# A change to a kernel

A Trainium2 kernel in raw Bass. Each change is traced through the code before it is run; then its result is given, and at the end why.

## The inputs

From the reference program:

~~~python
D_MODEL = 1024
BATCH = 1
SEQ = 256
DEPTH = 2
POOL_WINDOWS = (2, 4, 8, 16)
POOL_GROUPS = len(POOL_WINDOWS)
POOL_GROUP_DIM = D_MODEL // POOL_GROUPS
POOL_WIDTH = POOL_GROUPS * POOL_GROUP_DIM
ATTN_GROUPS = ((128, 1), (512, 4), (2048, 16))
HEADS_PER_GROUP = 4
N_HEADS = HEADS_PER_GROUP * len(ATTN_GROUPS)
HEAD_DIM = D_MODEL // 8
ATTN_WIDTH = N_HEADS * HEAD_DIM
ATTN_OUT = HEADS_PER_GROUP * HEAD_DIM
Q_BLOCK = 64
NEG_INF = -1e30
N_BUCKETS = 32
MAX_DISTANCE = 1024
D_FF = ((8 * D_MODEL // 3 + 255) // 256) * 256
CONV_WIDTH = 3
EPS = 1e-6
SPLITS = [int(s) for s in np.cumsum([POOL_WIDTH, ATTN_WIDTH, ATTN_WIDTH, ATTN_WIDTH, D_MODEL])]
IN_WIDTH = POOL_WIDTH + 3 * ATTN_WIDTH + 2 * D_MODEL
N_EVEN = (DEPTH + 1) // 2
N_ODD = DEPTH // 2
HGRN_DIM = D_MODEL // 2
HGRN_HEAD_DIM = 128
HGRN_HEADS = HGRN_DIM // HGRN_HEAD_DIM
HGRN_CHUNK = 64
S5_DIM = D_MODEL - HGRN_DIM
S5_GROUP = 16
S5_GROUPS = S5_DIM // S5_GROUP
S5_STATE = 64
S5_DT_MIN = 1e-3
def setup_inputs(seed=0):
    out = dict(first_inputs(seed))
    for name, value in second_inputs(seed + 1).items():
        if name != "x":
            out[name + "_2"] = value
    return out
def setup_inputs(seed=0):
    import zlib
    import numpy as np
    out = dict(_drawn_inputs(seed))
    spreads = {}
    factors = {'pool_scale': 2.943,
     'conv_b': 5.437,
     'norm_mix_g_2': 2.71,
     'norm_ffn_g_2': 2.87,
     'final_norm_g_2': 8.29,
     'hgrn_norm_g_2': 6.321,
     's5_a_re_2': 64.0,
     's5_a_im_2': 32.088,
     's5_log_dt_2': 31.768,
     's5_b_re_2': 43.904,
     's5_b_im_2': 45.08,
     's5_c_re_2': 44.056,
     's5_c_im_2': 44.656,
     's5_b_glu_2': 8.0,
     'mla_q_norm_g_2': 8.0,
     'mla_kv_norm_g_2': 8.0,
     'ffn_conv_b_2': 4.167}
    for name, (base, spread) in spreads.items():
        noise = np.random.default_rng([zlib.crc32(name.encode()), seed]).standard_normal(out[name].shape)
        drawn = base * np.exp(spread * noise) if base else spread * noise
        out[name] = __import__('jax').numpy.asarray(drawn.astype(out[name].dtype))
    for name, factor in factors.items():
        out[name] = (out[name] * factor).astype(out[name].dtype)
    return out
~~~

## The kernel

This version passes the check below. Parts that the changes do not touch are left out, as marked.

~~~python
from contextlib import ExitStack
import concourse.bass as bass
from concourse import mybir
import numpy as np
F32 = mybir.dt.float32
F32R = mybir.dt.float32r
I32 = mybir.dt.int32
ACT = mybir.ActivationFunctionType
ALU = mybir.AluOpType
AX = mybir.AxisListType
P = 128
S = 256
ST = S // P
D = 1024
DC = D // P
DH = 128
SLOTS = 4
# ... lines 18 to 21 left out
BUCKETS, MAX_DISTANCE = 32, 1024
TAB = 2 * S - 1
FF = 2816
# ... lines 25 to 30 left out
RAW = 4
SPL = 3
BANK = 512
SG, SP_ = 32, 64
SC = SG * SP_ // P
# ... lines 36 to 38 left out
T5 = 4
# ... lines 40 to 46 left out
class Block:
    def __init__(self, kind, n, ncol, kc, tiles, banks, start=True, stop=True, halves=False, fixed=None):
        self.kind, self.n, self.ncol, self.kc, self.tiles, self.banks = kind, n, ncol, kc, tiles, banks
        self.halves, self.fixed = halves, fixed
        self.start, self.stop, self.used = start, stop, kc * ncol
def ftiles(cols, kc, x0=0):
    return [(t * S, "f", [(c, x0 + c) for c in range(kc)], t * P, P, 0) for t in range(cols // P)]
# ... lines 54 to 57 left out
def make_plan():
    plan = []
    def ffn(n):
        for j in range(PAIRS):
            plan.append(Block("up_a", n, 256, DC, htiles(256, DC), 2, halves=True))
            plan.append(Block("up_g", n, 256, DC, htiles(256, DC), 2, halves=True))
        for j in range(4):
            for k, (c0, kc) in enumerate(((0, 8), (8, 8), (16, 6))):
                plan.append(Block("down", n, 256, kc, htiles(256, kc, c0), 2, k == 0, k == 2, True))
    for layer in range(2):
        for kind in "vqkug":
# ... lines 69 to 77 left out
        plan += [Block("wb", layer, 512, 4, ftiles(512, 4), 2) for _ in range(2)]
# ... lines 79 to 91 stand in the diff
    uk = [Block("uk", 0, 512, 2, ftiles(512, 2), 2) for _ in range(2)]
# ... lines 93 to 96 left out
    out, last, bank = 0, [0] * 8, 0
# ... lines 98 to 103 left out
        bank = bank if b.fixed is None else b.fixed
        b.bank = bank
# ... lines 106 to 111 left out
PLAN = make_plan()
# ... lines 113 to 115 left out
def last(kind, n=0):
    return max(i for i, b in enumerate(PLAN) if b.kind == kind and b.n == n)
def first(kind, n=0):
    return next(i for i, b in enumerate(PLAN) if b.kind == kind and b.n == n)
def at(kind, j, n=0):
# ... lines 121 to 133 left out
CCOL, NCONST = {}, 0
# ... lines 135 to 137 left out
class Side:
    def __init__(self, eng, own):
        self.eng, self.own, self.given, self.taken, self.last = eng, own, {}, {}, None
    def give(self, ins, sem=None):
        sem = sem or self.own
        ins.then_inc(sem, 1)
        self.given[sem.name] = self.given.get(sem.name, 0) + 1
        self.last = (sem, self.given[sem.name])
        return ins
    def take(self, sem, events=1):
        self.taken[sem.name] = self.taken.get(sem.name, 0) + events
        self.eng.wait_ge(sem, self.taken[sem.name])
    def settle(self):
        self.eng.wait_ge(*self.last)
def two_blocks_kernel(nc, a):
    ctx = ExitStack()
    with ctx:
        base = [(nc.sbuf_base + 31) // 32 * 32]
        def region(size):
            at = base[0]
            base[0] += size
            return at
        def tile(name, at, shape, dt=F32):
            return nc.alloc_sbuf_tensor_at(name, shape, dt, offset=at)
        K = 1024
# ... lines 163 to 168 left out
        x_hi, x_lo = x_two[:, :, 0, :], x_two[:, :, 1, :]
        at_tmp = region(8 * K)
        tmp = tile("tmp", at_tmp, [P, DC, S])
        r_bm, r_hid, r_gate, r_att = region(24 * K), region(45568), region(16 * K), region(14 * K)
        par = tile("par", region(NPAR * 4 + 31 & ~31), [P, NPAR])
        cst = tile("cst", region(NCONST * 4 + 31 & ~31), [P, NCONST])
        ones = tile("ones", region(512), [P, P])
        small = tile("small", region(256), [P, 64])
        rstd = tile("rstd", region(2080), [P, 2 * S + 2])
        gg = tile("gg", region(32), [P, DC])
# ... lines 179 to 185 stand in the diff
        kt = tile("kt", r_hid + 12 * K, [P, HEADS, S])
# ... lines 187 to 203 left out
        xb_two = tile("xb_two", r_gate, [P, DC, 2, S], F32R)
# ... lines 205 to 214 stand in the diff
        es = tile("es", r_att + 4 * K, [P, SC, NK])
# ... lines 216 to 220 left out
        fe, key, qb, cum, dd, eb, enb, v2, sgate, smask = (
            tile(n, r_hid + 4 * K * j, [P, 4 * S]) for j, n in enumerate(names))
        up = tile("up", r_hid + 40 * K, [P, 4, T5, NK])
        am = tile("am", r_att + 8 * K, [P, 8, P])
        ket = tile("ket", r_bm + 4 * K, [P, 8, P])
# ... lines 226 to 243 left out
        tab = tile("tab", r_gate, [P, 2, SLOTS, TAB + 1])
# ... lines 245 to 250 stand in the diff
        G = ctx.enter_context(nc.psum_tensor("gemm", [P, 4 * BANK], F32))
        A = ctx.enter_context(nc.psum_tensor("aux", [P, 4 * BANK], F32))
        ident = cst[:, CCOL["ident"]:CCOL["ident"] + P]
# ... lines 254 to 260 left out
        mx, nm, sums, rs = small[:, 28:29], small[:, 29:30], small[:, 30:31], small[:, 31:32]
        m_mx, m_nm, m_sums, m_rs = ([small[:, 48 + 4 * n + 2 * k:50 + 4 * n + 2 * k] for k in range(2)] for n in range(4))
        def vec(name, c):
            return par[:, COL[name] + c:COL[name] + c + 1]
        def out_banks(b):
            at = (b.bank % 4) * BANK
            return (G if b.bank < 4 else A)[:, at:at + b.banks * BANK]
# ... lines 268 to 272 left out
        def sem(name):
            return ctx.enter_context(nc.semaphore(name))
        x_in, par_in, cst_in = sem("x_in"), sem("par_in"), sem("cst_in")
        s5_in, s5b_in, pos_in, hot_in, s5c_in = sem("s5_in"), sem("s5b_in"), sem("pos_in"), sem("hot_in"), sem("s5c_in")
        relb_in, bm_in = sem("relb_in"), sem("bm_in")
        tab_out = [sem(f"tab_out{j}") for j in range(GROUPS)]
        raw_in = [sem(f"raw_in{j}") for j in range(RAW)]
        out_done = sem("out_done")
        w_hi_ready, w_lo_ready = sem("w_hi_ready"), sem("w_lo_ready")
        mm_done = sem("mm_done")
        read_out = sem("read_out")
        act_own, dve_own, pool_own = sem("act_own"), sem("dve_own"), sem("pool_own")
        ones_ready = sem("ones_ready")
        x_f32, x_hi_ready, x_ready = sem("x_f32"), sem("x_hi_ready"), sem("x_ready")
        pair_squared, sums_ready = sem("pair_squared"), sem("sums_ready")
        sq_ready, ms_ready, rms_ready = sem("sq_ready"), sem("ms_ready"), sem("rms_ready")
# ... lines 289 to 298 left out
        conv_mid, conv_done, act_ready, act_scaled, y_hi, y_ready = (
# ... lines 300 to 307 stand in the diff
        rden_ready, lbd_ready, lbe_ready = sem("rden_ready"), sem("lbd_ready"), sem("lbe_ready")
        f_ready, ln_ready, cum_ready, eb_ready, qd_ready = (sem("f_ready"), sem("ln_ready"), sem("cum_ready"),
                                                            sem("eb_ready"), sem("qd_ready"))
        att_ready, am_ready, ket_psum, ket_ready = sem("att_ready"), sem("am_ready"), sem("ket_psum"), sem("ket_ready")
# ... lines 312 to 320 left out
        def _(sp):
            def load(dst, src, s):
                sp.dma_start(dst, src).then_inc(s, 16)
            load(h[:, :, :], a["x"].rearrange("(c p) s -> p c s", p=P), x_in)
            load(par[:, :], a["params"], par_in)
            def weights(i):
                b = PLAN[i]
                if i >= RAW:
                    sp.wait_ge(mm_done, i - RAW + 1)
# ... lines 330 to 339 left out
            def store_table(g):
                sp.wait_ge(tab_copied, g + 1)
                load(tab_dram[g * SLOTS:(g + 1) * SLOTS].rearrange("h p n -> p h n"), tab[:, g % 2, :, :], tab_out[g])
            def load_bias(s):
                if s == 0:
                    for s_ in tab_out:
                        sp.wait_ge(s_, 16)
                    sp.wait_ge(s5_kept, 1)
                for q in range(ST):
                    src = bass.AP(tab_dram.tensor, s * P * (TAB + 1) + S - 1 - q * P,
                                  [[TAB, P], [SLOTS * P * (TAB + 1), GROUPS], [1, S]])
                    load(bm[:, q, s, :].rearrange("p (g n) -> p g n", g=GROUPS), src, bm_in)
            for i in range(RAW, N):
                weights(i)
                if i in (8, 10, 12):
# ... lines 355 to 364 stand in the diff
                load(out[:, 2 * j:2 * j + 2, :], tmp[:, 2 * j:2 * j + 2, :], out_done)
            sp.wait_ge(out_done, 4 * 16)
# ... lines 367 to 373 stand in the diff
                pe.wait_ge(w_lo_ready, i + 1)
                if b.freed:
                    pe.wait_ge(read_out, b.freed)
                todo = dict(chunks_at)
                mm = None
# ... lines 379 to 381 left out
                for part in parts:
                    for at, (off, kind, pairs, c0, n, t) in enumerate(b.tiles):
                        o = (b.bank * BANK if b.banks else 0) + off
                        for k in part:
# ... lines 386 to 394 left out
                            else:
                                out = dst[:, o:o + n]
                                tok = slice(t * P, (t + 1) * P)
                                two = [(hi[:, xc, tok], wh[:, wc, c0:c0 + n]), (hi[:, xc, tok], wl[:, wc, c0:c0 + n]),
                                       (lo[:, xc, tok], wh[:, wc, c0:c0 + n])]
# ... lines 400 to 405 stand in the diff
                wh = w_hi[i % SPL][:, 0:b.used].rearrange("p (c n) -> p c n", c=b.kc)
                wl = w_lo[i % RAW][:, 0:b.used].rearrange("p (c n) -> p c n", c=b.kc)
                pe.wait_ge(w_lo_ready, i + 1)
                if b.freed:
                    pe.wait_ge(read_out, b.freed)
# ... lines 411 to 428 left out
            def mean_square(chunks, outs):
                me.take(sq_ready)
                mm = None
                for cs, o in zip(chunks, outs):
                    for k, c in enumerate(cs):
                        mm = pe.matmul(A[:, o:o + S], ones[:, :], tmp[:, c, :], start=k == 0, stop=k == len(cs) - 1,
                                       skip_group_check=True)
                me.give(mm, ms_ready)
# ... lines 437 to 453 left out
            def ffn(n, between=()):
# ... lines 455 to 461 left out
                for j in range(12):
                    wait = {0: {0: (y_ready, 4)}, 1: {8: (y_ready, 4)}, 2: {16: (y_ready, 3)}}.get(j, ())
# ... lines 464 to 500 left out
            def mixer(layer):
# ... lines 502 to 535 left out
                for j in range(4):
# ... lines 537 to 567 stand in the diff
            i = first("eu")
# ... lines 569 to 589 left out
            def s5_from_inputs():
                me.take(bu_read)
                for g in range(4):
                    for d in range(T5):
                        pe.matmul(A[:, g * S + d * NK:(g + 1) * S], s5_k[:, g, d, :, :], up[:, g, 0:T5 - d, :],
# ... lines 595 to 601 stand in the diff
                        o = g * S + c * NK
                        for part in range(2):
                            for q in range(4):
                                m = pe.matmul(A[32 * q:32 * q + 32, o + 1:o + NK], s5_cw[:, part, 4 * g + q, c, :],
                                              s5_t[2 * part][:, 4 * g + q, 0:NK - 1], start=False, stop=part == 1,
                                              skip_group_check=True, tile_position=(0, 32 * q))
# ... lines 608 to 622 left out
            def chunk_state(n):
                if n == 0:
                    me.take(ket_ready)
                    pe.wait_ge(read_out, PLAN[first("ei") + 1].out)
# ... lines 627 to 633 left out
            def chunk_outputs():
                me.take(st_ready, 2)
                m = None
                for c in range(4):
                    for t in range(ST):
# ... lines 639 to 641 left out
                        for n in range(2 * t, 2 * t + 2):
                            if n:
                                oo = o + (n % 2) * CH
# ... lines 645 to 655 stand in the diff
            gemm(i + 4, x_hi, x_lo)
            s5_from_inputs()
# ... lines 658 to 675 stand in the diff
                m = None
                for c in cs:
                    m = pe.matmul(A[:, o:o + S], ones[:, :], sqm[:, c, :], start=c == cs[0], stop=c == cs[-1],
                                  skip_group_check=True)
# ... lines 680 to 688 left out
            def turned_q(j):
                pe.wait_ge(read_out, PLAN[at("uq", j)].out)
# ... lines 691 to 699 left out
            pe.wait_ge(read_out, PLAN[first("mp") + 1].out)
# ... lines 701 to 785 left out
        def _(act):
# ... lines 787 to 795 left out
            def split_next(i):
                split(i + SPL)
# ... lines 798 to 800 left out
            def hi(dst, src, scale=1.0):
                me.take(x_f32)
                me.give(act.activation(dst, src, ACT.Copy, scale=scale), x_hi_ready)
            def root(outs):
                me.take(ms_ready)
                for k, (dst, off, width, count_) in enumerate(outs):
                    ins = act.activation(dst, A[:, off:off + width], ACT.Sqrt, bias=eps, scale=1.0 / count_)
                me.give(ins, rms_ready)
            def feed(j, g, xh=x_hi, x=h, sq=tmp):
                for c in (2 * j, 2 * j + 1):
                    ins = act.activation(xh[:, c, :], x[:, c, :], ACT.Copy, scale=g(c))
                me.give(ins, x_hi_ready)
                me.give(act.activation(sq[:, 2 * j:2 * j + 2, :], x[:, 2 * j:2 * j + 2, :], ACT.Square), pair_squared)
            def named(name):
                return lambda c: vec(name, c)
            def feed_after(i, g, xh=x_hi, step=1, then=lambda k: None):
                for j in range(4):
                    for k in range(step - 1):
                        split_next(i + step * j + k)
                        then(step * j + k)
                    act.wait_ge(read_out, PLAN[i + step * j + step - 1].out)
                    feed(j, g, xh)
                    split_next(i + step * j + step - 1)
                    then(step * j + step - 1)
# ... lines 825 to 868 left out
            def mixer(layer):
# ... lines 870 to 896 left out
                act.wait_ge(mm_done, ip + 1)
# ... lines 898 to 940 left out
# ... lines 941 to 952 stand in the diff
                    ins = act.activation(sq2[:, c, :], h[:, c, :], ACT.Square, scale=vec("norm_f", c))
                me.give(ins, sq_ready)
# ... lines 955 to 963 stand in the diff
# ... lines 964 to 976 left out
            def sigmoid_in(j):
                act.wait_ge(gate_in, 19 + j)
                me.give(act.activation(sgate[:, j * BANK:(j + 1) * BANK], fe[:, j * BANK:(j + 1) * BANK], ACT.Tanh,
                                       scale=0.5), gate_ready)
# ... lines 981 to 990 left out
# ... lines 991 to 1024 stand in the diff
            root([(rstd[:, 0:S], 0, S, D)])
            def latents(j, cs, name, c0):
                act.wait_ge(read_out, PLAN[i + j].out)
# ... lines 1028 to 1060 left out
            for j in range(4):
                act.wait_ge(read_out, PLAN[i + j].out)
# ... lines 1063 to 1065 left out
            def squares(i):
                for j in range(4):
                    split_all(i + 3 * j, 3)
                    act.wait_ge(read_out, PLAN[i + 3 * j + 2].out)
# ... lines 1070 to 1073 left out
        def _(v):
# ... lines 1075 to 1083 left out
            def split_next(i):
                split(i + SPL)
            def lo(dst, src, hi_, scale=1.0):
                me.take(x_hi_ready)
                me.give(v.scalar_tensor_tensor(out=dst, in0=src, scalar=scale, in1=hi_.bitcast(F32), op0=ALU.mult,
                                               op1=ALU.subtract), x_ready)
# ... lines 1090 to 1092 left out
            def feed(j, g, xh=x_hi, xl=x_lo, x=h):
                me.take(x_hi_ready)
                for c in (2 * j, 2 * j + 1):
                    ins = v.scalar_tensor_tensor(out=xl[:, c, :], in0=x[:, c, :], scalar=g(c), in1=xh[:, c, :].bitcast(F32),
                                                 op0=ALU.mult, op1=ALU.subtract)
                me.give(ins, x_ready)
            def named(name):
                return lambda c: vec(name, c)
            def add_feed(i, g, xh=x_hi, xl=x_lo, step=1, then=lambda k: None):
                for j in range(4):
                    for k in range(step - 1):
                        split_next(i + step * j + k)
                        then(step * j + k)
                    add_h(i + step * j + step - 1, j)
                    me.settle()
                    if g is not None:
                        feed(j, g, xh, xl)
                    split_next(i + step * j + step - 1)
            def root(width=S):
                me.take(rms_ready)
                me.give(v.reciprocal(rstd[:, 0:width], rstd[:, 0:width]), rstd_ready)
                me.settle()
            def by_token(dst, i, chunks=2, r=0):
                scale = rstd[:, r:r + S].rearrange("p (o s) -> p o s", o=1).to_broadcast([P, chunks, S])
                me.give(v.tensor_tensor(dst, scale, psum(i)[:, 0:chunks * S].rearrange("p (c s) -> p c s", c=chunks),
                                        ALU.mult), read_out)
# ... lines 1119 to 1339 left out
            mixer(0)
# ... lines 1341 to 1347 stand in the diff
                me.settle()
                for q in range(4):
                    rows = slice(32 * q, 32 * q + 32)
# ... lines 1351 to 1355 left out
            me.give(v.reciprocal(rf[:, :], rf[:, :]))
# ... lines 1357 to 1362 stand in the diff
            me.give(v.reciprocal(rstd[:, 0:S], rstd[:, 0:S]))
# ... lines 1364 to 1377 left out
            def values(j):
                p = psum(i + 6 + j)
                for t in range(ST):
                    ins = v.tensor_scalar(v24[:, t, j * S:(j + 1) * S], p[:, t * S:(t + 1) * S], rstd[:, S + t:S + t + 1],
# ... lines 1382 to 1388 stand in the diff
                me.take(gate_ready)
                g = sgate[:, j * BANK:(j + 1) * BANK]
                gated(g, g, fe[:, j * BANK:(j + 1) * BANK])
            def chunk_state(n):
# ... lines 1393 to 1425 left out
            def s5_rotate_back():
# ... lines 1427 to 1433 left out
                me.give(v.tensor_tensor(t3, t2, es_, ALU.mult))
# ... lines 1435 to 1441 stand in the diff
            split_next(i + 1)
# ... lines 1443 to 1457 left out
            me.settle()
# ... lines 1459 to 1464 stand in the diff
            values(0)
# ... lines 1466 to 1468 left out
            v.tensor_tensor(enb[:, :], enb[:, :], key[:, :], ALU.mult)
# ... lines 1470 to 1475 stand in the diff
            for r in (0, CH):
                ins = v.copy_predicated(am[r:r + CH, :, r:r + CH],
# ... lines 1478 to 1517 stand in the diff
            root()
# ... lines 1519 to 1640 left out
        def _(g):
# ... lines 1642 to 1645 left out
            def sum_squares(between=()):
                me.take(pair_squared)
                for j in range(1, 4):
                    if between:
                        between[j - 1]()
                    me.take(pair_squared)
                    tt(tmp[:, 0:2, :], tmp[:, 0:2, :], tmp[:, 2 * j:2 * j + 2, :], ALU.add, sums_ready if j == 3 else None)
# ... lines 1653 to 1689 left out
            def by_group(x):
                return x.rearrange("p (g q) n -> p g q n", q=4)
            def wide(x):
                return by_group(x.rearrange("p (t o) -> p t o", o=1).to_broadcast([P, SC, 32]))
            def half(out, a, x, b, y, op, extra, signal=None):
# ... lines 1695 to 1721 stand in the diff
                g.memset(es[:, :, 0:1], 0.0)
# ... lines 1723 to 1754 left out
            for layer in range(2):
# ... lines 1756 to 1758 left out
                    sum_squares()
# ... lines 1760 to 1765 stand in the diff
                    for k in range(j + 1):
                        step = 1 << k
                        length -= step
                        dst = pool_w[k % 2]
# ... lines 1770 to 1774 left out
                    if j == 0:
                        g.wait_ge(mm_done, first("v", layer) + 2)
                    for c in range(2):
                        me.give(g.tensor_tensor(tmp[:, 2 * j + c, :], src[:, c, o:o + S], inv_count(j), ALU.mult))
# ... lines 1779 to 1794 stand in the diff
# ... lines 1795 to 1813 left out
    half = BUCKETS // 2
# ... lines 1815 to 1849 left out
def _weights(a):
# ... lines 1851 to 1859 left out
    for b in PLAN:
# ... lines 1861 to 1866 left out
        elif b.kind in base:
# ... lines 1868 to 1876 left out
        elif b.kind in even:
            w = e_in[:, even[b.kind] + j * 256:even[b.kind] + (j + 1) * 256]
# ... lines 1879 to 1886 stand in the diff
            two = uq[:, 2 * j:2 * j + 2]
            w = np.concatenate([two[:, 0, :128], two[:, 1, :128], two[:, 0, 128:], two[:, 1, 128:]], axis=1)
        elif b.kind in ("uk", "uv"):
# ... lines 1890 to 1893 left out
        elif b.kind in ("up_a", "up_g"):
# ... lines 1895 to 1919 left out
    s5_b = np.zeros((P, 2, SC, 32), np.float32)
    s5_c = np.zeros((P, 2, SC, 32), np.float32)
# ... lines 1922 to 1926 left out
    s5_d = np.zeros((P, 4, T5, 32), np.float32)
# ... lines 1928 to 1946 left out
~~~

## The check

Each version is built for the chip and then run in the instruction-level simulator with its race detector on. The run must end, and the outputs must be finite and agree with the reference within bounds. A version can fail by a data race, a semaphore race, a deadlock, NaN or inf, wrong values, a read of memory that it has not written, or a refusal by the build. The simulator fills memory that was never written with NaN and refuses most reads of bytes that still belong to an earlier tile.

## Change 1, to the kernel above

~~~diff
--- before.py
+++ after.py
@@ -79,13 +79,13 @@
         plan += [Block("wa", layer, 256, DC, ftiles(256, DC), 1) for _ in range(4)]
         plan += [Block("wo", layer, 256, DC, ftiles(256, DC), 1) for _ in range(4)]
         ffn(layer)
-    for kind in ("eu", "eu", "ef", "ef", "eq", "eq", "ei", "ei", "eg", "glu", "eg"):
+    for kind in ("eu", "eu", "ef", "ef", "eq", "eq", "ei", "ei", "eg", "eg", "glu"):
         if kind == "glu":
             plan.append(Block("glu", 0, 512, 4, ftiles(512, 4, 4), 2))
         else:
             plan.append(Block(kind, 0, 256, DC, ttiles(256, DC) if kind == "ei" else ftiles(256, DC), 1))
-    plan += [Block("eo", 0, 512, 4, ftiles(512, 4, 4), 2, True, False, fixed=2 * j) for j in range(2)]
-    plan += [Block("eo", 0, 256, 4, ftiles(256, 4), 1, False, True, fixed=j) for j in range(4)]
+    plan += [Block("eo", 0, 512, 4, ftiles(512, 4, 4 if j < 2 else 0), 2, j < 2, j >= 2, fixed=2 * (j % 2))
+             for j in range(4)]
     ffn(2)
     plan += [Block("mp", 0, 256, DC, ftiles(256, DC), 1) for _ in range(3)]
     uq = [Block("uq", 0, 384, 3, ftiles(384, 3, 3), 2) for _ in range(4)]
@@ -179,7 +179,7 @@
         cos_r = tile("cos_r", region(K), [P, 1, S])
         sin_r = tile("sin_r", region(K), [P, 1, S])
         s5_st = tile("s5_st", region(512), [P, 8, SC])
-        s5_c = tile("s5_c", region(4 * K), [P, 2, SC, 32])
+        s5_bc = tile("s5_bc", region(4 * K), [P, 2, SC, 32])
         assert base[0] <= nc.sbuf_usable_end, base[0]
         bm = tile("bm", r_bm, [P, ST, SLOTS, GROUPS * S])
         qt = tile("qt", r_hid, [P, HEADS, S])
@@ -205,10 +205,9 @@
         xb_hi, xb_lo = xb_two[:, :, 0, :], xb_two[:, :, 1, :]
         s5_v = tile("s5_v", r_bm, [P, 2, 4, T5, 4, 32])
         s5_w = s5_v.rearrange("p r g c q n -> p r g c (q n)")
-        s5_b = tile("s5_b", r_bm + 16 * K, [P, 2, SC, 32])
         s5_d = tile("s5_d", r_bm + 20 * K, [P, 4, T5, 32])
         s5_k = tile("s5_k", r_bm + 16 * K, [P, 4, T5, 4, 32])
-        s5_vtmp = tile("s5_vtmp", r_bm + 22 * K, [P, SC, 32])
+        s5_made = tile("s5_made", r_gate, [P, 2, 4, T5, 4, 32])
         s5_cw = tile("s5_cw", r_gate, [P, 2, SC, T5, 32])
         s5_tmp = tile("s5_tmp", r_att + 12 * K, [P, SC, 32])
         ec = tile("ec", r_att, [P, SC, NK])
@@ -245,6 +244,8 @@
         hot = tile("hot", r_att + 2 * K, [BUCKETS + 1, GROUPS * (TAB + 1)])
         relb = tile("relb", r_att + 8 * K, [BUCKETS + 1, HEADS])
         assert 7 * NB <= 24 * K and 13 * K + 3 * NB <= 24 * K
+        v_dram = nc.dram_tensor("s5_inputs", (P, 2 * SC * T5 * 32), F32, kind="Internal").ap()
+        cw_dram = nc.dram_tensor("s5_outputs", (P, 2 * SC * T5 * 32), F32, kind="Internal").ap()
         tab_dram = nc.dram_tensor("bias_table", (HEADS, P, TAB + 1), F32, kind="Internal").ap()
         pool_w = [tile(f"pool_w{j}", region(2176), [P, 2, S + 2 * PADT]) for j in range(2)]
         assert base[0] <= nc.sbuf_usable_end, base[0]
@@ -300,8 +301,11 @@
             sem("conv_mid"), sem("conv_done"), sem("act_ready"), sem("act_scaled"), sem("y_hi"), sem("y_ready"))
         low_ready, x_scaled, gated_ready = sem("low_ready"), sem("x_scaled"), sem("gated_ready")
         gate_in, rf_ready, rstd_ready, ms2_ready = sem("gate_in"), sem("rf_ready"), sem("rstd_ready"), sem("ms2_ready")
-        s5d_in, v_ready, cw_ready, k_psum, k_kept = (sem("s5d_in"), sem("v_ready"), sem("cw_ready"), sem("k_psum"),
-                                                     sem("k_kept"))
+        s5d_in, k_psum, k_kept = sem("s5d_in"), sem("k_psum"), sem("k_kept")
+        v_made, v_out, v_in = sem("v_made"), sem("v_out"), sem("v_in")
+        cw_made, cw_out, cw_in = sem("cw_made"), sem("cw_out"), sem("cw_in")
+        o_scaled, head_ready, heads_spread, pair_done, h_added = (
+            sem("o_scaled"), sem("head_ready"), sem("heads_spread"), sem("pair_done"), sem("h_added"))
         w_psum, w_kept, up_ready = sem("w_psum"), sem("w_kept"), sem("up_ready")
         e_ready, smask_ready, am_zero = sem("e_ready"), sem("smask_ready"), sem("am_zero")
         h_normed, h_ready = sem("h_normed"), sem("h_ready")
@@ -355,10 +359,22 @@
                     store_table((i - 8) // 2)
                 if 14 <= i < 14 + SLOTS:
                     load_bias(i - 14)
+                if i == 20:
+                    load(s5_bc[:, :, :, :], a["s5_b"], s5b_in)
+                if i == first("v", 1) + 11:
+                    sp.wait_ge(v_made, 1)
+                    load(v_dram, s5_made.rearrange("p r g c q n -> p (r g c q n)"), v_out)
+                    load(s5_bc[:, :, :, :], a["s5_c"], s5c_in)
+                if i == first("v", 1) + 18:
+                    sp.wait_ge(cw_made, 1)
+                    load(cw_dram, s5_cw.rearrange("p r t c n -> p (r t c n)"), cw_out)
                 if i == first("pool", 1) + RAW:
-                    load(s5_b[:, :, :, :], a["s5_b"], s5b_in)
-                    load(s5_c[:, :, :, :], a["s5_c"], s5c_in)
-                    load(s5_d[:, :, :], a["s5_d"], s5d_in)
+                    sp.wait_ge(v_out, 16)
+                    load(s5_v.rearrange("p r g c q n -> p (r g c q n)"), v_dram, v_in)
+                    load(s5_d[:, :, :, :], a["s5_d"], s5d_in)
+                if i == first("wo", 1) + RAW:
+                    sp.wait_ge(cw_out, 16)
+                    load(s5_cw.rearrange("p r t c n -> p (r t c n)"), cw_dram, cw_in)
             out = a["out"].rearrange("(c p) s -> p c s", p=P)
             for j in range(4):
                 sp.wait_ge(final_ready, j + 1)
@@ -367,7 +383,7 @@
         @block.tensor
         def _(pe):
             me = Side(pe, None)
-            def gemm(i, hi, lo, chunks_at=(), dst=G):
+            def gemm(i, hi, lo, chunks_at=(), dst=G, middle=False):
                 b = PLAN[i]
                 wh = w_hi[i % SPL][:, 0:b.used].rearrange("p (c n) -> p c n", c=b.kc)
                 wl = w_lo[i % RAW][:, 0:b.used].rearrange("p (c n) -> p c n", c=b.kc)
@@ -400,6 +416,8 @@
                             for m, (lhs, rhs) in enumerate(two):
                                 mm = pe.matmul(out, lhs, rhs, start=fresh and m == 0, stop=end and m == 2,
                                                skip_group_check=True)
+                        if middle and at == 1:
+                            me.give(mm, pair_done)
                 me.give(mm, mm_done)
             def gemm_halves(i, both, chunks_at=()):
                 b = PLAN[i]
@@ -537,31 +555,35 @@
                     gemm(first("wa", layer) + j, po_h, po_l, {0: (x_ready, 1), 4: (x_ready, 1)} if j == 0 else ())
                 for j in range(4):
                     gemm(first("wo", layer) + j, ph, pl, BY_PAIR if j == 0 else ())
-                ffn(layer, {1: s5_within, **{2 + b: lambda b=b: s5_turned(b) for b in range(8)}} if layer else {})
-            def s5_within():
-                me.take(v_ready)
-                pe.wait_ge(s5d_in, 16)
-                pe.wait_ge(s5c_in, 16)
-                pe.matmul(A[:, 0:BANK], ident, s5_d.rearrange("p g d n -> p (g d n)"), start=True, stop=False,
-                          skip_group_check=True)
+                ffn(layer, {j: lambda j=j: s5_part(j) for j in range(9)} if layer else {})
+            def s5_part(j):
+                if j < 4:
+                    s5_within(j)
+                if j:
+                    s5_turned(j - 1)
+            def s5_within(g):
+                if g == 0:
+                    pe.wait_ge(v_in, 16)
+                    pe.wait_ge(s5d_in, 16)
+                    pe.wait_ge(cw_made, 1)
+                    pe.matmul(A[:, 0:BANK], ident, s5_d.rearrange("p g d n -> p (g d n)"), start=True, stop=False,
+                              skip_group_check=True)
                 m = None
-                for g in range(4):
-                    for d in range(T5):
-                        o = (4 * g + d) * 32
-                        for part in range(2):
-                            for q in range(4):
-                                m = pe.matmul(A[32 * q:32 * q + 32, o:o + 32], s5_v[:, part, g, T5 - 1 - d, q, :],
-                                              s5_c[:, part, 4 * g + q, :], start=False, stop=part == 1,
-                                              skip_group_check=True, tile_position=(0, 32 * q))
-                me.give(m, k_psum)
+                for d in range(T5):
+                    o = (4 * g + d) * 32
+                    for part in range(2):
+                        for q in range(4):
+                            m = pe.matmul(A[32 * q:32 * q + 32, o:o + 32], s5_v[:, part, g, T5 - 1 - d, q, :],
+                                          s5_bc[:, part, 4 * g + q, :], start=False, stop=part == 1,
+                                          skip_group_check=True, tile_position=(0, 32 * q))
+                if g == 3:
+                    me.give(m, k_psum)
             def s5_turned(b):
-                if b == 1:
-                    me.take(k_kept)
-                if b >= 2:
+                if b:
                     me.take(w_kept)
-                o, m = ((b + 1) % 2) * BANK, None
-                for k in range(4):
-                    m = pe.transpose(A[:, o + k * P:o + (k + 1) * P], s5_w[:, b // 4, b % 4, k, :], ident)
+                m = None
+                for c in range(T5):
+                    m = pe.transpose(A[:, BANK + c * P:BANK + (c + 1) * P], s5_w[:, b % 2, b // 2, c, :], ident)
                 me.give(m, w_psum)
             for layer in range(2):
                 mixer(layer)
@@ -595,7 +617,7 @@
                                   start=g % 2 == 0 and d == 0, stop=False, skip_group_check=True)
             def s5_from_states():
                 me.take(s_ready)
-                me.take(cw_ready)
+                pe.wait_ge(cw_in, 16)
                 m = None
                 for g in range(4):
                     for c in range(T5):
@@ -645,11 +667,28 @@
                                 m = pe.matmul(A[:, oo:oo + CH], st[:, n - 1, c, :], q4[:, c, n * CH:(n + 1) * CH],
                                               start=False, stop=n % 2 == 1, skip_group_check=True)
                 me.give(m, o_ready)
+            def heads_squared():
+                me.take(sq_ready)
+                m = None
+                for c in range(4):
+                    m = pe.matmul(A[32 * c:32 * c + 32, 2 * BANK:2 * BANK + S], ones[:, 0:32], tmp[:, c, :],
+                                  start=True, stop=True, skip_group_check=True, tile_position=(0, 32 * c))
+                me.give(m, ms_ready)
+            def spread_heads():
+                me.take(head_ready)
+                m = None
+                for c in range(4):
+                    rows = slice(32 * c, 32 * c + 32)
+                    m = pe.matmul(A[:, 2 * BANK + c * S:2 * BANK + (c + 1) * S], smask[rows, 0:P], dd[rows, 0:S],
+                                  start=True, stop=True, skip_group_check=True, tile_position=(32 * c, 0))
+                me.give(m, heads_spread)
             gemm(i, x_hi, x_lo, BY_PAIR)
-            me.take(w_kept, 2)
+            me.take(w_kept)
+            me.take(k_kept)
             norm(tokens=False)
+            gemm(i + 1, x_hi, x_lo)
             sums_of_squares(sq2, DC, pairs=1, bank=1, tokens=False, ready=ms2_ready)
-            for j in range(1, 4):
+            for j in range(2, 4):
                 gemm(i + j, x_hi, x_lo)
             token_columns()
             s5_state_inputs()
@@ -658,18 +697,21 @@
             for j in range(5, 8):
                 gemm(i + j, x_hi, x_lo)
             s5_from_states()
+            gemm(i + 8, x_hi, x_lo)
             chunk_scores()
-            chunk_state(0)
-            gemm(i + 8, x_hi, x_lo)
-            chunk_state(1)
+            gemm(i + 9, x_hi, x_lo)
+            for n in range(3):
+                chunk_state(n)
             me.take(am_ready)
             gemm(first("glu"), xb_hi, xb_lo, {4: (x_ready, 1)})
-            chunk_state(2)
             chunk_outputs()
-            mean_square([[0], [1], [2], [3]], [2 * BANK, 2 * BANK + S, 3 * BANK, 3 * BANK + S])
-            gemm(i + 10, x_hi, x_lo)
-            for j in range(6):
-                gemm(first("eo") + j, xb_hi, xb_lo, {0: {4: (x_ready, 1)}, 2: {0: (x_ready, 1)}}.get(j, ()))
+            heads_squared()
+            ie = first("eo")
+            gemm(ie, xb_hi, xb_lo, {4: (x_ready, 1)})
+            spread_heads()
+            gemm(ie + 1, xb_hi, xb_lo)
+            gemm(ie + 2, xb_hi, xb_lo, {0: (x_ready, 1)}, middle=True)
+            gemm(ie + 3, xb_hi, xb_lo, middle=True)
             ffn(2)
             def latent_sums(cs, o, tokens=None):
                 me.take(sq_ready)
@@ -941,12 +983,11 @@
             ffn(0, lambda i: feed_after(i, named("norm1.1"), step=3))
             mixer(1)
             def s5_turned(k):
-                b = k - 2
+                b = k - 1
                 if 0 <= b < 8:
                     me.take(w_psum)
-                    o = ((b + 1) % 2) * BANK
-                    me.give(act.activation(s5_w[:, b // 4, b % 4, :, :].rearrange("p c n -> p (c n)"),
-                                           A[:, o:o + BANK], ACT.Copy), w_kept)
+                    me.give(act.activation(s5_w[:, b % 2, b // 2, :, :].rearrange("p c n -> p (c n)"),
+                                           A[:, BANK:2 * BANK], ACT.Copy), w_kept)
             def feed_two(i):
                 feed_after(i, lambda c: gg[:, c:c + 1], step=3, then=s5_turned)
                 for c in range(DC):
@@ -955,9 +996,9 @@
             ffn(1, feed_two)
             i = first("eu")
             root([(rf[:, :], 0, S, D)])
+            split_next(i)
             me.take(rf_ready)
             me.give(act.activation(rstd[:, 0:S], rstd[:, 0:S], ACT.Sqrt, bias=eps, scale=1.0 / D), rms_ready)
-            split_next(i)
             for c in range(DC):
                 ins = act.activation(h[:, c, :], h[:, c, :], ACT.Copy, scale=vec("norm_f", c))
             me.give(ins, h_normed)
@@ -991,34 +1032,48 @@
             act.activation(enb[:, :], cum[:, :], ACT.Exp, scale=-1.0)
             me.give(act.activation(dd[:, :], dd[:, :], ACT.Exp), eb_ready)
             split_next(i + 7)
-            me.take(ket_psum)
-            me.give(act.activation(ket.rearrange("p k n -> p (k n)"), A[:, 2 * BANK:4 * BANK], ACT.Copy), ket_ready)
             me.take(ys_ready)
             me.give(act.activation(tmp[:, 4:8, :].rearrange("p g (n c) -> p g n c", c=T5),
                                    A[:, 0:2 * BANK].rearrange("p (g c n) -> p g n c", g=4, c=T5), ACT.Gelu_apprx_tanh))
             me.settle()
             me.give(act.activation(xb_hi[:, 4:8, :], tmp[:, 4:8, :], ACT.Copy), x_hi_ready)
+            split_next(i + 8)
             act.wait_ge(h_ready, 1)
             sigmoid_in(0)
-            split_next(i + 8)
+            me.take(ket_psum)
+            me.give(act.activation(ket.rearrange("p k n -> p (k n)"), A[:, 2 * BANK:4 * BANK], ACT.Copy), ket_ready)
+            split_next(i + 9)
+            sigmoid_in(1)
             ig = first("glu")
             p = psum(ig)
             for k in range(4):
                 ins = act.activation(z_second[:, k * S:(k + 1) * S], p[:, k * S:(k + 1) * S], ACT.Tanh, bias=hbglu[:, k:k + 1],
                                      scale=0.5)
             me.give(ins, gate_ready)
+            split_next(ig)
             hi(xb_hi[:, 4:8, :], tmp[:, 4:8, :], 0.5)
-            split_next(ig)
             me.take(o_ready)
             me.give(act.activation(tmp[:, 0:4, :].rearrange("p c s -> p (c s)"), A[:, 0:2 * BANK], ACT.Square), sq_ready)
-            root([(dd[:, 0:BANK], 2 * BANK, BANK, DH), (dd[:, BANK:2 * BANK], 3 * BANK, BANK, DH)])
-            sigmoid_in(1)
-            split_next(i + 10)
-            hi(xb_hi[:, 0:4, :], tmp[:, 0:4, :])
+            root([(dd[:, 0:S], 2 * BANK, S, DH)])
+            for c in range(4):
+                ins = act.activation(key[:, c * S:(c + 1) * S], A[:, c * S:(c + 1) * S], ACT.Copy, scale=vec("hgrn_g", c))
+            me.give(ins, o_scaled)
             ie = first("eo")
             split_next(ie)
+            hi(xb_hi[:, 0:4, :], tmp[:, 0:4, :])
             split_next(ie + 1)
-            feed_after(ie + 2, named("ffn.0"))
+            def feed_pair(j):
+                if j % 2:
+                    act.wait_ge(read_out, PLAN[ie + 2 + j // 2].out)
+                else:
+                    me.take(h_added)
+                feed(j, named("ffn.0"))
+            feed_pair(0)
+            feed_pair(1)
+            split_next(ie + 2)
+            feed_pair(2)
+            feed_pair(3)
+            split_next(ie + 3)
             ffn(2, lambda i: feed_after(i, named("mix.1"), step=3))
             i = first("mp")
             split_next(i)
@@ -1341,7 +1396,7 @@
             ffn(0, named("norm1.1"))
             mixer(1)
             def s5_within(k):
-                if k != 1:
+                if k != 4:
                     return
                 me.take(k_psum)
                 me.give(v.memset(s5_k[:, :, :, :, :], 0.0))
@@ -1357,6 +1412,7 @@
             me.settle()
             me.give(v.tensor_tensor(rf2[:, :], rf[:, :], rf[:, :], ALU.mult))
             me.settle()
+            split_next(i)
             me.take(ms2_ready)
             me.give(v.tensor_tensor(rstd[:, 0:S], rf2[:, :], A[:, BANK:BANK + S], ALU.mult), rf_ready)
             me.take(rms_ready)
@@ -1382,7 +1438,7 @@
                                           None, ALU.mult)
                 me.give(ins, read_out)
             def gate_block(j):
-                by_token(fe[:, j * BANK:(j + 1) * BANK].rearrange("p (c s) -> p c s", c=2), i + (8, 10)[j])
+                by_token(fe[:, j * BANK:(j + 1) * BANK].rearrange("p (c s) -> p c s", c=2), i + 8 + j)
                 me.settle()
                 me.give(v.tensor_copy(small[:, 42:43], small[:, 0:1]), gate_in)
             def gate_times(j):
@@ -1435,7 +1491,6 @@
                 me.settle()
                 me.give(v.tensor_tensor(t3, t3, extra, ALU.add), s_ready)
             chunked(0)
-            split_next(i)
             chunked(1)
             me.settle()
             me.give(v.tensor_copy(small[:, 43:44], small[:, 0:1]), up_ready)
@@ -1459,6 +1514,7 @@
             c16 = cum.rearrange("p (c s) -> p c s", s=CH)
             last = c16[:, :, CH - 1:CH].to_broadcast([P, 16, CH])
             me.give(v.tensor_tensor(dd.rearrange("p (c s) -> p c s", s=CH), last, c16, ALU.subtract), cum_ready)
+            v.memset(smask[:, 0:P], 1.0 / 32)
             me.take(tok_ready)
             me.give(v.tensor_copy(rstd[:, S:S + 2], G[:, 3 * BANK:3 * BANK + S].rearrange("p (t n) -> p t n", t=ST)[:, :, 0]))
             me.settle()
@@ -1470,6 +1526,8 @@
             me.give(v.tensor_tensor(dd[:, :], dd[:, :], key[:, :], ALU.mult), qd_ready)
             values(1)
             split_next(i + 7)
+            lo(xb_lo[:, 4:8, :], tmp[:, 4:8, :], xb_hi[:, 4:8, :])
+            gate_block(0)
             me.take(att_ready)
             me.take(am_zero)
             att = G[:, 3 * BANK:4 * BANK].rearrange("p (k n) -> p k n", n=CH)
@@ -1478,40 +1536,51 @@
                                         ccausal[r:r + CH, :].rearrange("p (o n) -> p o n", o=1).to_broadcast([CH, 8, CH]),
                                         att[r:r + CH, :, :])
             me.give(ins, am_ready)
+            split_next(i + 8)
+            gate_block(1)
             chunk_state(0)
-            lo(xb_lo[:, 4:8, :], tmp[:, 4:8, :], xb_hi[:, 4:8, :])
-            gate_block(0)
             chunk_state(1)
-            split_next(i + 8)
+            chunk_state(2)
             gate_times(0)
+            gate_times(1)
+            split_next(i + 9)
             me.take(gate_ready)
             z = tmp[:, 4:8, :].rearrange("p c s -> p (c s)")
             gated(z, z_second[:, :], z, x_f32)
             me.settle()
             me.give(v.tensor_copy(small[:, 46:47], small[:, 0:1]), read_out)
-            chunk_state(2)
             lo(xb_lo[:, 4:8, :], tmp[:, 4:8, :], xb_hi[:, 4:8, :], 0.5)
             split_next(first("glu"))
             me.take(rms_ready)
-            me.give(v.reciprocal(dd[:, :], dd[:, :]))
-            gate_block(1)
+            me.give(v.reciprocal(dd[:, 0:S], dd[:, 0:S]), head_ready)
+            me.take(o_scaled)
             me.settle()
-            for c in range(4):
-                cs = slice(c * S, (c + 1) * S)
-                ins = v.scalar_tensor_tensor(out=key[:, cs], in0=A[:, c * S:(c + 1) * S],
-                                             scalar=vec("hgrn_g", c), in1=dd[:, cs], op0=ALU.mult, op1=ALU.mult)
-            me.give(ins)
-            gate_times(1)
-            me.settle()
-            me.give(v.scalar_tensor_tensor(out=tmp[:, 0:4, :].rearrange("p c s -> p (c s)"), in0=key[:, :], scalar=0.5,
-                                           in1=sgate[:, :], op0=ALU.mult, op1=ALU.mult), x_f32)
-            split_next(i + 10)
-            lo(xb_lo[:, 0:4, :], tmp[:, 0:4, :], xb_hi[:, 0:4, :])
+            me.give(v.scalar_tensor_tensor(out=key[:, :], in0=key[:, :], scalar=0.5, in1=sgate[:, :], op0=ALU.mult,
+                                           op1=ALU.mult))
             ie = first("eo")
             split_next(ie)
+            me.take(heads_spread)
+            me.settle()
+            me.give(v.tensor_tensor(tmp[:, 0:4, :].rearrange("p c s -> p (c s)"), key[:, :], A[:, 2 * BANK:4 * BANK],
+                                    ALU.mult), x_f32)
+            lo(xb_lo[:, 0:4, :], tmp[:, 0:4, :], xb_hi[:, 0:4, :])
             split_next(ie + 1)
             me.take(h_ready)
-            add_feed(ie + 2, named("ffn.0"))
+            def add_pair(j):
+                b = PLAN[ie + 2 + j // 2]
+                if j % 2:
+                    v.wait_ge(mm_done, ie + 3 + j // 2)
+                else:
+                    me.take(pair_done)
+                hh = h[:, 2 * j:2 * j + 2, :].rearrange("p c s -> p (c s)")
+                me.give(v.tensor_tensor(hh, hh, out_banks(b)[:, (j % 2) * BANK:(j % 2 + 1) * BANK], ALU.add),
+                        read_out if j % 2 else h_added)
+                me.settle()
+                feed(j, named("ffn.0"))
+            for j in range(4):
+                add_pair(j)
+            split_next(ie + 2)
+            split_next(ie + 3)
             ffn(2, named("mix.1"))
             i = first("mp")
             split_next(i)
@@ -1695,27 +1764,25 @@
                 tt(out, x, wide(a), ALU.mult)
                 tt(extra, y, wide(b), ALU.mult)
                 tt(out, out, extra, op, signal)
-            def s5_inputs(j, part):
-                if (j, part) == (T5 - 1, 0):
-                    g.wait_ge(s5b_in, 16)
-                a, b = (kr_, ki_) if j == T5 - 1 else (lr, li)
-                src = [by_group(s5_b[:, k, :, :]) if j == T5 - 1 else s5_v[:, k, :, j + 1, :, :] for k in range(2)]
-                extra = by_group(s5_vtmp[:, :, :])
-                if part == 0:
-                    half(s5_v[:, 0, :, j, :, :], a, src[0], b, src[1], ALU.subtract, extra)
-                else:
-                    half(s5_v[:, 1, :, j, :, :], a, src[1], b, src[0], ALU.add, extra, v_ready if j == 0 else None)
-            def s5_minus():
+            extra = by_group(pool_w[0].rearrange("p a b -> p (a b)")[:, 0:SC * 32].rearrange("p (t n) -> p t n", t=SC))
+            def s5_inputs():
+                g.wait_ge(s5b_in, 16)
+                for j in range(T5 - 1, -1, -1):
+                    new = j == T5 - 1
+                    a, b = (kr_, ki_) if new else (lr, li)
+                    re, im = (by_group(s5_bc[:, k, :, :]) if new else s5_made[:, k, :, j + 1, :, :] for k in range(2))
+                    half(s5_made[:, 0, :, j, :, :], a, re, b, im, ALU.subtract, extra)
+                    half(s5_made[:, 1, :, j, :, :], a, im, b, re, ALU.add, extra, None if j else v_made)
+            def s5_outputs():
+                g.wait_ge(v_out, 16)
                 g.wait_ge(s5c_in, 16)
-                me.give(g.tensor_scalar(s5_c[:, 1, :, :], s5_c[:, 1, :, :], -1.0, None, ALU.mult))
-                me.settle()
-            def s5_outputs(j, part):
-                src = [by_group(s5_cw[:, k, :, j - 1, :] if j else s5_c[:, k, :, :]) for k in range(2)]
-                out, extra = by_group(s5_cw[:, part, :, j, :]), by_group(s5_tmp[:, :, :])
-                if part == 0:
-                    half(out, lr, src[0], li, src[1], ALU.add, extra)
-                else:
-                    half(out, lr, src[1], li, src[0], ALU.subtract, extra, cw_ready if j == T5 - 1 else None)
+                me.give(g.tensor_scalar(s5_bc[:, 1, :, :], s5_bc[:, 1, :, :], -1.0, None, ALU.mult))
+                me.settle()
+                for j in range(T5):
+                    re, im = (by_group(s5_cw[:, k, :, j - 1, :] if j else s5_bc[:, k, :, :]) for k in range(2))
+                    half(by_group(s5_cw[:, 0, :, j, :]), lr, re, li, im, ALU.add, extra)
+                    half(by_group(s5_cw[:, 1, :, j, :]), lr, im, li, re, ALU.subtract, extra,
+                         cw_made if j == T5 - 1 else None)
             def turns():
                 one = [x.rearrange("p (t o) -> p t o", o=1) for x in (m4, c4, s4)]
                 g.memset(ec[:, :, 0:1], 1.0)
@@ -1760,6 +1827,9 @@
                 else:
                     g.wait_ge(tab_ready, GROUPS)
                 me.give(g.memset(ub[:, :, :], 0.0), u_zero)
+                if layer:
+                    s5_inputs()
+                    s5_outputs()
                 for j in range(4):
                     g.wait_ge(read_out, PLAN[first("u", layer) + j].out)
                     src, length = ub[:, 2 * j:2 * j + 2, :], S + 2 * PADT
@@ -1779,16 +1849,9 @@
                     me.settle()
                     me.give(g.tensor_tensor(tmp[:, 2 * j:2 * j + 2, :], tmp[:, 2 * j:2 * j + 2, :],
                                             ub[:, 2 * j:2 * j + 2, PADT:PADT + S], ALU.subtract), pooled)
-            for j in (3, 2, 1, 0):
-                for part in range(2):
-                    s5_inputs(j, part)
-            s5_minus()
-            g.wait_ge(read_out, PLAN[first("wo", 1)].out)
-            sum_squares([lambda: s5_outputs(0, 0), lambda: s5_outputs(0, 1), lambda: s5_outputs(1, 0)])
+            sum_squares()
             ffn(1)
-            for j in range(1, T5):
-                for part in range(j == 1, 2):
-                    s5_outputs(j, part)
+            me.settle()
             turns()
             sum_squares()
             g.wait_ge(read_out, PLAN[first("down", 1) + 11].out)
@@ -1879,8 +1942,8 @@
         elif b.kind == "glu":
             w = a["s5_w_glu_2"][0]
         elif b.kind == "eo":
-            r, c0 = (512, 512 * j) if j < 2 else (0, 256 * (j - 2))
-            w = a["even_w_out_2"][0][r:r + 512, c0:c0 + b.ncol]
+            r, c0 = 512 * (j < 2), 512 * (j % 2)
+            w = a["even_w_out_2"][0][r:r + 512, c0:c0 + 512]
         elif b.kind == "mp":
             w = mla[:, cols]
         elif b.kind == "uq":
~~~

### Trace

1. Hunks in order.
 - Plan: order becomes eg, eg, glu, and `eo` is four 512-column blocks at fixed banks 0, 2, 0, 2.
 - SBUF: `s5_c` becomes `s5_bc`; `s5_b` and `s5_vtmp` go; `s5_made` is added at `r_gate`.
 - DRAM and semaphores: `v_dram`, `cw_dram`; v_made/out/in, cw_made/out/in, and the head and pair semaphores.
 - SP: five load/store points.
 - PE: `middle`; `s5_within(g)` over A bank 0; turns in A bank 1; `heads_squared`; `spread_heads` in A banks 2-3; new order of e blocks.
 - ACT and DVE: matching reorder, `o_scaled`, `feed_pair`, `add_pair`.
 - Pool: S5 preparation moves before the pooling loop, with scratch in `pool_w[0]`.
 - Weights: `eo` slices.

2. Sizes. `s5_made` has 2*4*4*4*32 = 4096 floats, 16 KiB, exactly `r_gate`; `s5_cw` has 2*16*4*32 = 4096, also 16 KiB. `extra` takes 16*32 = 512 floats of a 2176-byte (544-float) tile. `s5_d` is 4-dimensional and now indexed with four slices. `s5_bc` keeps the size of `s5_c`. No space problem.

3. `eo` weights: j=0,1 take rows 512.. and columns 0, 512 with x chunks 4..7 and start; j=2,3 take rows 0.. with chunks 0..3 and stop. Banks 0-1 and 2-3 each receive both halves. The sum is complete.

4. `s5_bc` life. It is loaded with B at i==20. Pool waits `s5b_in`, builds `s5_made`, and the last `half` gives `v_made`. SP waits `v_made, 1`, stores `s5_made` and loads C into the same tile. Pool waits `v_out, 16` and `s5c_in, 16`, negates the imaginary half, settles, and writes `s5_cw` over `s5_made`. Is C read by PE before the negation? `pe.wait_ge(cw_made, 1)` is after it. Closed.

5. Can SP block forever? At v1+11 it waits for `v_made`; Pool needs only the earlier `s5b_in` and layer-1 work already fed. At v1+18 it waits for `cw_made`; Pool needs `v_out` and `s5c_in`, both issued. `u_zero` is given before the S5 work. No cycle.

6. Turn loop. The parts run between the 12 down blocks. j=0: within(0). j=1: within(1), turned(0). j=3: within(3), `k_psum`, turned(2). j=8: turned(7). turned(b) rewrites group b//2, so at j=3 it touches group 1, whose products were issued at j=1. ACT uses b=k-1, k=1..8. PE takes `w_kept` for b=1..7 and once more before `norm`: 8 gives, 8 takes. DVE runs at k==4; `add_feed` calls `then` for 0,1,3,4,6,7,9,10, so 4 occurs. The bank-1 rewrite waits for ACT. Counts hold.

7. `s5_k` covers r_bm+16K..24K, over `s5_d` at 20K. The memset follows `me.take(k_psum)`, given by the last product, after the ident matmul. Closed.

8. E-block order. DVE gives read_out for i+8, i+9, then glu, matching the new plan. `gate_ready` is given by sigmoid 0, sigmoid 1, glu; taken by `gate_times(0)`, `gate_times(1)`, z. `x_ready`: gelu low, glu low at 0.5, heads low; taken by glu, `ie`, `ie+2`. ACT splits i+8, i+9, glu, ie, ie+1, ie+2, ie+3; DVE the same. Weights for glu (i+10) come from `split_next(i + 7)`, before PE needs them. The bank rule and `chunk_state` body are left out and are not guessed at.

9. Heads. `heads_squared` writes sums in four 32-row quadrants; root and reciprocal give `dd[:, 0:S]`. `spread_heads` multiplies 32 rows by 1/32, restoring each value. `smask` is rewritten by DVE after the cumulative work and before `head_ready`. ACT writes `key` after `o_ready`; DVE takes `o_scaled`. Values are right.
 On silicon, row tiles 0 and 32 both write A bank 2, and 64 and 96 both write bank 3, with nothing between. The Trainium skill's PSUM page says different row tiles writing one bank and quadrant together collide. Whether the simulator tests this between two PE instructions is not shown, so this is a possible fault.

10. `add_pair`: for j=0, `pair_done` fires after tile at==1, the end of bank 0 of the block, if `parts` is one part (lines left out). j=1 waits mm_done ie+3, j=3 waits ie+4. Reads of bank 0 run beside writes of bank 1: disjoint.

11. `s5_v` reload at pool+RAW: SP has `mm_done` >= first("pool",1)+1, the guard under which `s5_b` was loaded in the passing code, and Pool's writes to `s5_v` waited for that load. SP waits `v_out` first. Same strength.

12. `r_gate` and the second spill. After `cw_made`, SP at v1+18 issues `load(cw_dram, s5_cw..., cw_out)`, a DMA that reads all 16 KiB of `r_gate`. Who waits for it? The only wait is `sp.wait_ge(cw_out, 16)` at first("wo",1)+RAW. Is `r_gate` written in between? The old Pool code built `s5_cw` there only after `read_out` of the first `wo`, and the new code spills it and loads it back at wo+RAW, so the region appears to serve the mixer meanwhile. The gate blocks fit: 2048 gate rows by 256 tokens is 16 floats-by-256 per partition, 16 KiB. With v, q, k of 6 blocks and u of 4, the g blocks start at v1+22. The writer lines are left out, but `cw_out` is a new name and no diff line gives the mixer a wait on it.

13. Does anything transitive close it? Block v1+22's weights are issued on SP after the store, and their `raw_in` increment reaches the splits, then PE, then the gate writer. That chain orders issue of the store. The Trainium skill's DMA page states that completion is not FIFO per issuing engine, and only the full 16 means all data landed. The first spill was guarded on Pool by `g.wait_ge(v_out, 16)`; the second has no counterpart. Likely the gate write and the DMA read of the same SBUF bytes are therefore unordered.

14. Weighing. The strongest finding is the unguarded read of `s5_cw` by the `cw_out` DMA against the mixer's reuse of `r_gate`, met in mixer(1), before the row-tile sharing in step 9. It is tempered by the hidden writer and by the possibility that the detector takes one queue's DMAs as ordered. Deadlock, shapes and values trace clean. The forecast is a data race.

Verdict before the run: it fails with a data race (chance of passing: 42 in 100).

### Result

The version failed with a data race.

~~~text
PsumBankConflict: PSUM bank conflict (core 0): PE WRITE(aux) and the earlier PE WRITE(aux) both use PSUM bank 6, partitions 0-31, and nothing orders them: the earlier instruction is PE instruction #7110 and engine PE is only synchronized with PE instructions through #7061. PSUM collision: two Tensor Engine matmuls from different row tiles (stationary operands at SBUF partitions 0 and 32, tiling mode 32x128) write the same PSUM bank quadrant (partitions 0-127 and 0-127) without ordering. The PE array runs different row tiles of one tiling mode concurrently; on trn2 this is NRT error 1004 (PSUM_COLLISION) at 4 or more fp32 columns per matmul and silently wrong sums at 1-2 columns.
Prior Instruction I-8253 :  PE Matmult wait:S[head_ready]>=1 out=[dt.float32@aux_set+1024:[[2048, 128], [1, 256]]] in=[dt.float32@dd_109_set:[[1024, 32], [1, 256]], dt.float32@mask_114_set:[[1024, 32], [1, 128]]] start_tensor_calc=True stop_tensor_calc=True tile_size=(32, 128) tile_position=(0, 0) 
Current Instruction I-8254 :  PE Matmult out=[dt.float32@aux_set+1280:[[2048, 128], [1, 256]]] in=[dt.float32@dd_109_set+32768:[[1024, 32], [1, 256]], dt.float32@mask_114_set+32768:[[1024, 32], [1, 128]]] start_tensor_calc=True stop_tensor_calc=True tile_size=(32, 128) tile_position=(32, 0) 
~~~

## Trying a fix

Step 9 found this: `spread_heads` issues #7110 from row tile 32 into A bank 2 (message bank 6) behind row tile 0, unordered; tiles 64 and 96 do likewise in bank 3. Each matmul must signal completion and hold the next; DVE then counts four signals.

~~~diff
--- before.py
+++ after.py
@@ -682,5 +682,7 @@
                     m = pe.matmul(A[:, 2 * BANK + c * S:2 * BANK + (c + 1) * S], smask[rows, 0:P], dd[rows, 0:S],
                                   start=True, stop=True, skip_group_check=True, tile_position=(32 * c, 0))
-                me.give(m, heads_spread)
+                    me.give(m, heads_spread)
+                    if c < 3:
+                        me.take(heads_spread)
             gemm(i, x_hi, x_lo, BY_PAIR)
             me.take(w_kept)
@@ -1560,5 +1562,5 @@
             ie = first("eo")
             split_next(ie)
-            me.take(heads_spread)
+            me.take(heads_spread, 4)
             me.settle()
             me.give(v.tensor_tensor(tmp[:, 0:4, :].rearrange("p c s -> p (c s)"), key[:, :], A[:, 2 * BANK:4 * BANK],
~~~

PE waits for counts 1, 2 and 3 between the four matmuls, so no two row tiles write A bank 2 or bank 3 together. Each uncounted increment follows the wait, and DVE waits for 4, the total, so no semaphore race or deadlock arises. No memory is added. The remaining risk is a hidden fault in the reworked `add_pair` and `feed_pair` tail, or in the `r_gate` reuse, although mixer(1) seems to have run without a message. Chance of passing: 82 in 100.

The patched version passed the check.

The run confirms the cure in the check; it was not run on a chip. It orders more than needed: the wait between c=1 and c=2 separates banks 2 and 3, which do not conflict. The four row tiles can no longer overlap. The try's "issues #7110 from row tile 32" is false: the message numbers the earlier instruction #7110, which is row tile 0.

## Why change 1 failed

The deciding rule stands in the message and in the Trainium skill's PSUM page: different row tiles of one tiling mode may not write one bank and quadrant at the same time, and program order on the Tensor Engine does not prevent it. Before the change `mean_square` used `ones[:, :]`, all 128 rows, so these sums had no row tiles.

A chip would be harmed too: the matmuls write 256 fp32 columns, and the page gives the error from 4 columns up.

The trace in hindsight. The finding ranked first was the wrong cause; step 9 held the real one as "a possible fault", and the message settles its doubt whether two PE writes are checked.

Step 14 is false in placing the `cw_out` read as a race "met in mixer(1), before the row-tile sharing": the first error came from `spread_heads`. Step 13's "therefore unordered" does not hold in the simulator. The patched version keeps that spill unchanged and no race was reported, so the doubt is closed for the simulator only; the ordering lines are not printed.

Step 6's placement of parts and step 10's single `parts` rested on left-out lines.

To carry over. When a change adds matmuls with different row positions in `tile_position`, and no wait on the earlier one's completion stands before the later one, compute each output's PSUM bank and quadrants. Two row tiles of one tiling mode sharing both need an ordering, or separate banks or quadrants. An output moved to another bank must also be ordered after the earlier accesses of that bank and quadrant by other engines.
